# One shared pool for the transposed attention weights, a packed per-head tile, whole-row value products, and retimed stages

A Trainium2 kernel in Tile, reviewed for correctness before it was run.

## The reference

~~~python
import math
import jax, jax.numpy as jnp
from jax import lax
import numpy as np
D_MODEL = 1024
BATCH = 1
SEQ = 512
DEPTH = 2
CHUNK = 64
Q_BLOCK = 128
HEAD_DIM = 64
N_HEADS_DIFF = 4
DIFF_V_DIM = 2 * HEAD_DIM
N_HEADS_SB = 8
N_HEADS_FOX = 8
W_DIFF = N_HEADS_DIFF * DIFF_V_DIM
W_SB = N_HEADS_SB * HEAD_DIM
W_FOX = N_HEADS_FOX * HEAD_DIM
D_MIX = W_DIFF + W_SB + W_FOX
ROT_DIM = HEAD_DIM // 4
ROPE_THETA = 500000.0
NORM_EPS = 1e-6
IN_SPLITS = [W_DIFF, W_DIFF, W_DIFF, W_DIFF,
             W_SB, W_SB, W_SB, W_SB,
             W_FOX, W_FOX, W_FOX, W_FOX,
             N_HEADS_FOX]
D_IN = sum(IN_SPLITS)
kernel_name = "hybrid_diff_stickbreak_fox_block"
def rms_norm(x, gain):
    xf = x.astype(jnp.float32)
    y = xf * lax.rsqrt(jnp.mean(xf * xf, axis=-1, keepdims=True) + NORM_EPS)
    return (y * gain.astype(jnp.float32)).astype(x.dtype)
def rope_tables(seq):
    pos = jnp.arange(seq, dtype=jnp.float32)
    inv_freq = ROPE_THETA ** (-jnp.arange(0, ROT_DIM, 2, dtype=jnp.float32) / ROT_DIM)
    ang = pos[:, None] * inv_freq[None, :]
    return jnp.cos(ang), jnp.sin(ang)
def apply_partial_rope(t, cos, sin):
    rot, rest = t[..., :ROT_DIM], t[..., ROT_DIM:]
    r1, r2 = rot[..., :ROT_DIM // 2], rot[..., ROT_DIM // 2:]
    rot = jnp.concatenate([r1 * cos - r2 * sin, r2 * cos + r1 * sin], axis=-1).astype(t.dtype)
    return jnp.concatenate([rot, rest], axis=-1)
def diff_attention(q, k, v, lam, lambda_init, sub_gain):
    seq = q.shape[3]
    scale = q.shape[-1] ** -0.5
    chunk_id = jnp.arange(seq) // CHUNK
    outs = []
    for i in range(seq // Q_BLOCK):
        q0, q1 = i * Q_BLOCK, (i + 1) * Q_BLOCK
        s = jnp.einsum('bhcqd,bhckd->bhcqk', q[:, :, :, q0:q1], k[:, :, :, :q1]).astype(jnp.float32) * scale
        allowed = chunk_id[:q1][None, :] <= chunk_id[q0:q1][:, None]
        p = jax.nn.softmax(jnp.where(allowed, s, -jnp.inf), axis=-1)
        w = p[:, :, 0] - lam * p[:, :, 1]
        outs.append(jnp.einsum('bhqk,bhkd->bhqd', w, v[:, :, :q1].astype(jnp.float32)))
    o = jnp.concatenate(outs, axis=2)
    return rms_norm(o, sub_gain) * (1.0 - lambda_init)
def stick_breaking_attention(q, k, v):
    seq = q.shape[2]
    scale = q.shape[-1] ** -0.5
    pos = jnp.arange(seq)
    outs = []
    for i in range(seq // Q_BLOCK):
        q0, q1 = i * Q_BLOCK, (i + 1) * Q_BLOCK
        z = jnp.einsum('bhqd,bhkd->bhqk', q[:, :, q0:q1], k[:, :, :q1]).astype(jnp.float32) * scale
        strict = pos[:q1][None, :] < pos[q0:q1][:, None]
        log_keep = jnp.where(strict, jax.nn.log_sigmoid(-z), 0.0)
        log_rest = lax.cumsum(log_keep, axis=3, reverse=True) - log_keep
        a = jnp.where(strict, jnp.exp(jax.nn.log_sigmoid(z) + log_rest), 0.0)
        outs.append(jnp.einsum('bhqk,bhkd->bhqd', a, v[:, :, :q1].astype(jnp.float32)))
    return jnp.concatenate(outs, axis=2)
def forgetting_attention(q, k, v, cum_log_f):
    seq = q.shape[2]
    scale = q.shape[-1] ** -0.5
    pos = jnp.arange(seq)
    outs = []
    for i in range(seq // Q_BLOCK):
        q0, q1 = i * Q_BLOCK, (i + 1) * Q_BLOCK
        logits = jnp.einsum('bhqd,bhkd->bhqk', q[:, :, q0:q1], k[:, :, :q1]).astype(jnp.float32) * scale
        logits = logits + cum_log_f[:, :, q0:q1, None] - cum_log_f[:, :, None, :q1]
        causal = pos[:q1][None, :] <= pos[q0:q1][:, None]
        p = jax.nn.softmax(jnp.where(causal, logits, -jnp.inf), axis=-1)
        outs.append(jnp.einsum('bhqk,bhkd->bhqd', p, v[:, :, :q1].astype(jnp.float32)))
    return jnp.concatenate(outs, axis=2)
def hybrid_layer(x, w_in, f_bias, lam_vec, subln, w_out, g_pre, g_post, layer_idx, cos, sin):
    b, s, _ = x.shape
    dt = x.dtype
    h = rms_norm(x, g_pre)
    p = h @ w_in
    split_at = np.cumsum(IN_SPLITS)[:-1].tolist()
    qa, ka, va, ga, qs, ks, vs, gs, qf, kf, vf, gf, ff = jnp.split(p, split_at, axis=-1)
    def heads(t, n, d):
        return t.reshape(b, s, n, d).transpose(0, 2, 1, 3)
    def merge(t):
        return t.transpose(0, 2, 1, 3).reshape(b, s, -1).astype(dt)
    qa = apply_partial_rope(qa.reshape(b, s, N_HEADS_DIFF, 2, HEAD_DIM).transpose(0, 2, 3, 1, 4), cos, sin)
    ka = apply_partial_rope(ka.reshape(b, s, N_HEADS_DIFF, 2, HEAD_DIM).transpose(0, 2, 3, 1, 4), cos, sin)
    lambda_init = 0.8 - 0.6 * math.exp(-0.3 * layer_idx)
    lv = lam_vec.astype(jnp.float32)
    lam = jnp.exp(jnp.sum(lv[0] * lv[1])) - jnp.exp(jnp.sum(lv[2] * lv[3])) + lambda_init
    ya = merge(diff_attention(qa, ka, heads(va, N_HEADS_DIFF, DIFF_V_DIM), lam, lambda_init, subln))
    ya = ya * jax.nn.silu(ga)
    yb = merge(stick_breaking_attention(heads(qs, N_HEADS_SB, HEAD_DIM), heads(ks, N_HEADS_SB, HEAD_DIM),
                                        heads(vs, N_HEADS_SB, HEAD_DIM)))
    yb = yb * jax.nn.silu(gs)
    log_f = jax.nn.log_sigmoid((ff + f_bias).astype(jnp.float32)).transpose(0, 2, 1)
    cum_log_f = jnp.cumsum(log_f, axis=-1)
    yc = merge(forgetting_attention(heads(qf, N_HEADS_FOX, HEAD_DIM), heads(kf, N_HEADS_FOX, HEAD_DIM),
                                    heads(vf, N_HEADS_FOX, HEAD_DIM), cum_log_f))
    yc = yc * jax.nn.silu(gf)
    y = jnp.concatenate([ya, yb, yc], axis=-1) @ w_out
    return x + rms_norm(y, g_post)
def setup_inputs(seed: int = 0) -> dict:
    key = jax.random.key(seed)
    ks = jax.random.split(key, 8)
    x = jax.random.normal(ks[0], (BATCH, SEQ, D_MODEL), jnp.float32)
    w_in = jax.random.normal(ks[1], (DEPTH, D_MODEL, D_IN), jnp.float32) * D_MODEL ** -0.5
    forget_bias = jax.random.uniform(ks[2], (DEPTH, N_HEADS_FOX), jnp.float32, minval=1.0, maxval=4.0)
    diff_lambda = 0.1 * jax.random.normal(ks[3], (DEPTH, 4, HEAD_DIM), jnp.float32)
    diff_subln = 1.0 + 0.02 * jax.random.normal(ks[4], (DEPTH, DIFF_V_DIM), jnp.float32)
    w_out = jax.random.normal(ks[5], (DEPTH, D_MIX, D_MODEL), jnp.float32) * D_MIX ** -0.5
    pre_norm = 1.0 + 0.02 * jax.random.normal(ks[6], (DEPTH, D_MODEL), jnp.float32)
    post_norm = 1.0 + 0.02 * jax.random.normal(ks[7], (DEPTH, D_MODEL), jnp.float32)
    return {"x": x, "w_in": w_in, "forget_bias": forget_bias, "diff_lambda": diff_lambda,
            "diff_subln": diff_subln, "w_out": w_out, "pre_norm": pre_norm, "post_norm": post_norm}
def reference(x, w_in, forget_bias, diff_lambda, diff_subln, w_out, pre_norm, post_norm):
    cos, sin = rope_tables(x.shape[1])
    for l in range(DEPTH):
        x = hybrid_layer(x, w_in[l], forget_bias[l], diff_lambda[l], diff_subln[l], w_out[l],
                         pre_norm[l], post_norm[l], l, cos, sin)
    return x
_drawn_inputs = setup_inputs
def setup_inputs(seed=0):
    import zlib
    import numpy as np
    out = dict(_drawn_inputs(seed))
    spreads = {}
    factors = {'diff_subln': 10.127}
    for name, (base, spread) in spreads.items():
        noise = np.random.default_rng([zlib.crc32(name.encode()), seed]).standard_normal(out[name].shape)
        drawn = base * np.exp(spread * noise) if base else spread * noise
        out[name] = __import__('jax').numpy.asarray(drawn.astype(out[name].dtype))
    for name, factor in factors.items():
        out[name] = (out[name] * factor).astype(out[name].dtype)
    return out
~~~

## The kernel before

This version passed the check below.

~~~python
import math
from contextlib import ExitStack
import numpy as np
import concourse.bass as bass
import concourse.tile as tile
from concourse import mybir
from concourse._compat import with_exitstack
F32 = mybir.dt.float32
F32R = mybir.dt.float32r
BF16 = mybir.dt.bfloat16
AF = mybir.ActivationFunctionType
ALU = mybir.AluOpType
D = 1024
S = 512
DEPTH = 2
KC = D // 128
NT = S // 128
D_IN = 6152
EPS = 1e-6
BIG = 1e30
UW = 256
T2_BUFS = 8
FIRST_SPLIT = {0: -29000, 1: -27500, 2: 1335, 3: 4015}
CONST_COLS = {}
def host_consts():
    f = np.float32
    idx = np.arange(128)
    ident = np.eye(128, dtype=f)
    k, q = idx[None, :], idx[:, None]
    chunk = np.where(k // 64 <= q // 64, f(0), f(BIG)).astype(f)
    causal = np.where(k <= q, f(0), f(BIG)).astype(f)
    pos = np.arange(S, dtype=f)
    rot = 16
    inv = (f(500000.0) ** (-np.arange(0, rot, 2, dtype=f) / f(rot))).astype(f)
    ang = (pos[None, :] * inv[:, None]).astype(f)
    c, s = np.cos(ang).astype(f), np.sin(ang).astype(f)
    ct = np.ones((128, S), f)
    st = np.zeros((128, S), f)
    for b in (0, 64):
        ct[b:b + 8], ct[b + 8:b + 16] = c, c
        st[b:b + 8], st[b + 8:b + 16] = -s, s
    parts = [("ident", ident), ("chunk", chunk[:, ::-1]), ("causal", causal), ("rope", np.concatenate([ct, st], axis=1))]
    off = 0
    for n, a in parts:
        CONST_COLS[n] = (off, off + a.shape[1])
        off += a.shape[1]
    return np.ascontiguousarray(np.concatenate([a for _, a in parts], axis=1))
CONSTS = host_consts()
@with_exitstack
def hybrid_kernel(ctx, tc, x, w_in, forget_bias, diff_lambda, diff_subln, w_out, pre_norm, post_norm, consts, out):
    nc = tc.nc
    P = lambda name, bufs, **kw: ctx.enter_context(tc.tile_pool(name=name, bufs=bufs, **kw))
    PS = bass.MemoryType.PSUM
    const = P("const", 1)
    lay = P("lay", 1)
    raw_p = P("raw", 3)
    whl_p = P("whl", 4)
    qk_p = P("qk", 4)
    v_p = P("v", 2)
    o_p = P("o", 3)
    t2_p = P("t2", T2_BUFS)
    pt0_p = P("pT0", 2)
    pt1_p = P("pT1", 2)
    cb_p = P("cb", 2)
    cm_p = P("cm", 3)
    oj_p = P("oj", 1)
    t1_p = P("t1", 3)
    sm_p = P("sm", 3)
    pj_p = P("pj", 3, space=PS)
    s_p = P("s", 2, space=PS)
    pt_p = P("pt", 2, space=PS)
    ov_p = P("ov", 1, space=PS)
    dram = P("dram", 1, space=bass.MemoryType.DRAM)
    xs = dram.tile([S, D], F32, name="xs")
    cs = dram.tile([DEPTH, 8, S], F32, name="cs")
    C = {}
    def load_consts():
        t = C["masks"]
        nc.vector.memset(t[:, 128:512], 0.0)
        C["chunk"] = t[:, 0:512]
        C["causal"] = const.tile([128, 128], F32, name="c_causal")
        for nm, d in (("chunk", t[:, 0:128]), ("causal", C["causal"])):
            a, b = CONST_COLS[nm]
            nc.sync.dma_start(out=d, in_=consts[:, a:b])
    def load_ident():
        a, b = CONST_COLS["ident"]
        t = C["masks"] = const.tile([128, 640], F32, name="c_masks")
        C["ident"] = t[:, 512:640]
        C["first"] = t[:, 128:640]
        nc.sync.dma_start(out=C["ident"], in_=consts[:, a:b])
    def load_rope():
        a, b = CONST_COLS["rope"]
        C["rope"] = pt1_p.tile([128, 2, S], F32, name="rope", tag="pT1")
        nc.sync.dma_start(out=C["rope"], in_=consts[:, a:b])
    mhalf = const.tile([128, 1], F32, name="mhalf")
    const.tile([128, 24], F32, name="pad0")
    swap = [(j + 8) % 16 if j < 16 else j for j in range(32)]
    def small(name, n=1):
        return sm_p.tile([128, n], F32, name=name, tag=name)
    def t2(name, shape=None):
        return t2_p.tile(shape or [128, S], F32, name=name, tag="t2")
    def rstd_of(ss, scale, name):
        m = small("m" + name)
        nc.gpsimd.tensor_scalar(out=m, in0=ss, scalar1=scale, scalar2=EPS, op0=ALU.mult, op1=ALU.add)
        r = small("r" + name)
        nc.gpsimd.tensor_tensor(out=r, in0=m, in1=mhalf, op=ALU.pow)
        return r
    main, side = [], []
    now = [0.0]
    def do(cost, fn):
        main.append((now[0], 1, len(main), fn))
        now[0] += cost
    def at(t, fn):
        side.append((t, 0, len(side), fn))
    halves = []
    st_load = [0]
    st_split = [0]
    def add_in_unit(l, c0, extra=None):
        w = UW + (8 if extra is not None else 0)
        k0 = len(halves)
        for h in range(2):
            rows = w_in[l, h * 512:(h + 1) * 512]
            src = [(rows[:, c0:c0 + UW].rearrange("(k p) c -> p k c", p=128), 0, UW)]
            if extra is not None:
                src.append((rows[:, extra:extra + 8].rearrange("(k p) c -> p k c", p=128), UW, w))
            halves.append(dict(src=src, shape=[4, w], pool=whl_p, tag="whl", lead=9500 if h == 0 else 8000))
        return k0
    def add_v_unit(l, c0):
        k0 = len(halves)
        for h in range(4):
            src = w_in[l, h * 256:(h + 1) * 256, c0:c0 + S].rearrange("(k p) c -> p k c", p=128)
            halves.append(dict(src=[(src, 0, S)], shape=[2, S], pool=whl_p, tag="whl", lead=(9500, 8000, 5100, 3800)[h]))
        return k0
    def add_out_unit(l, kc0, half, pool, tag):
        src = w_out[l, kc0 * 128:(kc0 + 2) * 128, half * S:(half + 1) * S].rearrange("(k p) c -> p k c", p=128)
        halves.append(dict(src=[(src, 0, S)], shape=[2, S], pool=pool, tag=tag, lead=10833))
        return len(halves) - 1
    def load_to(k):
        while st_load[0] < min(k, len(halves)):
            h = halves[st_load[0]]
            h["raw"] = raw_p.tile([128] + h["shape"], F32, name="raw", tag="raw")
            for src, lo, hi in h["src"]:
                nc.sync.dma_start(out=h["raw"][:, :, lo:hi], in_=src)
            st_load[0] += 1
    def split_to(k):
        while st_split[0] < min(k, len(halves)):
            h = halves[st_split[0]]
            load_to(st_split[0] + 1)
            raw = h.pop("raw")
            hl = h["pool"].tile([128, 2] + h["shape"], F32R, name="hl", tag=h["tag"])
            nc.scalar.activation(out=hl[:, 0], in_=raw, func=AF.Copy)
            n = h["shape"][0]
            m = {"dve": 0, "both": n // 2}.get(h.get("lo"), n)
            for k in range(m):
                for c in range(0, h["shape"][1] // UW * UW, UW):
                    e = h["shape"][1] if c + 2 * UW > h["shape"][1] else c + UW
                    nc.gpsimd.tensor_tensor(out=hl[:, 1, k, c:e], in0=raw[:, k, c:e], in1=hl[:, 0, k, c:e].bitcast(F32),
                                            op=ALU.subtract)
            if m < n:
                nc.vector.tensor_tensor(out=hl[:, 1, m:n], in0=raw[:, m:n], in1=hl[:, 0, m:n].bitcast(F32),
                                        op=ALU.subtract)
            h["hl"] = hl
            st_split[0] += 1
            load_to(st_split[0] + 3)
    def mm3(ps, lh, ll, rh, rl, first, last):
        nc.tensor.matmul(out=ps, lhsT=lh, rhs=rh, start=first, stop=False)
        nc.tensor.matmul(out=ps, lhsT=lh, rhs=rl, start=False, stop=False)
        nc.tensor.matmul(out=ps, lhsT=ll, rhs=rh, start=False, stop=last)
    def proj_T(k0, c, hT, done):
        st = {}
        def go(q):
            if q == 0:
                st["ps"] = pj_p.tile([128, S], F32, name="pj", tag="pj")
            for kc in range(2 * q, 2 * q + 2):
                w = halves[k0 + kc // 4]["hl"][:, :, kc % 4, c * 128:(c + 1) * 128]
                h = hT()
                mm3(st["ps"], w[:, 0], w[:, 1], h[0][:, kc], h[1][:, kc], kc == 0, kc == KC - 1)
        for q in range(4):
            do(1296, lambda q=q: go(q))
        for t, fn in done(st):
            at(now[0] + t, fn)
    def proj_N(k0, w, tt, hT, done):
        st = {}
        sl = slice(tt * 128, (tt + 1) * 128)
        def go(q):
            if q == 0:
                st["ps"] = pj_p.tile([128, w], F32, name="pj", tag="pj")
            for kc in range(4 * q, 4 * q + 4):
                u = halves[k0 + kc // 4]["hl"][:, :, kc % 4, :]
                h = hT()
                mm3(st["ps"], h[0][:, kc, sl], h[1][:, kc, sl], u[:, 0], u[:, 1], kc == 0, kc == KC - 1)
        for q in range(2):
            do(1290, lambda q=q: go(q))
        for t, fn in done(st):
            at(now[0] + t, fn)
    def proj_V(k0, tt, hT, done):
        st = {}
        sl = slice(tt * 128, (tt + 1) * 128)
        def go(q):
            if q == 0:
                st["ps"] = pj_p.tile([128, S], F32, name="pj", tag="pj")
            h = hT()
            for kc in range(2 * q, 2 * q + 2):
                u = halves[k0 + q]["hl"][:, :, kc % 2]
                mm3(st["ps"], h[0][:, kc, sl], h[1][:, kc, sl], u[:, 0], u[:, 1], kc == 0, kc == KC - 1)
        for q in range(4):
            do(1296, lambda q=q: go(q))
        at(now[0], lambda: done(st["ps"]))
    def pre_norm_stages(st, tt, hT):
        def squares():
            ss = small("ss", 2)
            st["xn"] = [t2("xn") for _ in range(2)]
            nc.scalar.activation(out=st["xn"][0], in_=st["x"][0], func=AF.Square, accum_out=ss[:, 0:1])
            nc.vector.tensor_tensor_reduce(out=st["xn"][1], in0=st["x"][1], in1=st["x"][1], scale=1.0, scalar=D * EPS,
                                           op0=ALU.mult, op1=ALU.add, accum_out=ss[:, 1:2])
            ms = small("ms")
            nc.gpsimd.tensor_scalar(out=ms, in0=ss[:, 0:1], scalar1=ss[:, 1:2], scalar2=1.0 / D,
                                    op0=ALU.add, op1=ALU.mult)
            st["r"] = small("rpre")
            nc.gpsimd.tensor_tensor(out=st["r"], in0=ms, in1=mhalf, op=ALU.pow)
        def scale(h):
            nc.vector.scalar_tensor_tensor(out=st["xn"][h], in0=st["x"][h], scalar=st["r"], in1=st["g"][h],
                                           op0=ALU.mult, op1=ALU.mult)
        def turn(h):
            pt = pt_p.tile([128, 4, 128], F32, name="pt", tag="pt")
            for j in range(4):
                nc.tensor.transpose(out=pt[:, j], in_=st["xn"][h][:, j * 128:(j + 1) * 128], identity=C["ident"])
            ht = hT()
            hi = ht[0][:, 4 * h:4 * h + 4, tt * 128:(tt + 1) * 128]
            nc.scalar.activation(out=hi, in_=pt, func=AF.Copy)
            nc.vector.tensor_tensor(out=ht[1][:, 4 * h:4 * h + 4, tt * 128:(tt + 1) * 128],
                                    in0=pt, in1=hi.bitcast(F32), op=ALU.subtract)
        return squares, lambda: scale(0), lambda: scale(1), lambda: turn(0), lambda: turn(1)
    def load_layer(c, l):
        fb = lay.tile([128, 8], F32, name="fb", tag="fb")
        nc.sync.dma_start(out=fb, in_=forget_bias[l].partition_broadcast(128))
        lv = cb_p.tile([128, 4, 64], F32, name="lv", tag="cb")
        nc.sync.dma_start(out=lv, in_=diff_lambda[l].partition_broadcast(128))
        sb = lay.tile([128, 1], F32, name="sb", tag="sb")
        nc.sync.dma_start(out=sb, in_=diff_subln[l].unsqueeze(1))
        c.update(fb=fb, lv=lv, sb=sb)
    def layer_consts(c, l):
        lv = c["lv"]
        d = small("d", 2)
        lj = oj_p.tile([128, 2, 64], F32, name="lj", tag="oj")
        for j in range(2):
            nc.vector.tensor_tensor_reduce(out=lj[:, j], in0=lv[:, 2 * j], in1=lv[:, 2 * j + 1], scale=1.0,
                                           scalar=0.0, op0=ALU.mult, op1=ALU.add, accum_out=d[:, j:j + 1])
        e = small("e", 2)
        nc.scalar.activation(out=e, in_=d, func=AF.Exp)
        li = 0.8 - 0.6 * math.exp(-0.3 * l)
        c["nlam"] = nl = lay.tile([128, 1], F32, name="nlam", tag="nlam")
        nc.vector.scalar_tensor_tensor(out=nl, in0=e[:, 1:2], scalar=-li, in1=e[:, 0:1],
                                       op0=ALU.add, op1=ALU.subtract)
        c["sub"] = sub = lay.tile([128, 1], F32, name="sub", tag="sub")
        nc.vector.tensor_scalar(out=sub, in0=c["sb"], scalar1=1.0 - li, scalar2=None, op0=ALU.mult)
    def new_gain():
        t = qk_p.tile([128, 2, S], F32, name="gain", tag="kd")
        return [t[:, 0], t[:, 1]]
    def load_gain(g, src):
        for h, t in enumerate(g):
            nc.sync.dma_start(out=t, in_=src[h * S:(h + 1) * S].partition_broadcast(128))
    H = (slice(0, 64), slice(64, 128))
    def rope_stages(st, scale):
        def turn():
            ps = st["ps"]
            sh = t2("sh")
            nc.vector.stream_shuffle(out=sh, in_=ps, mask=swap)
            ra = t2("ra")
            nc.vector.scalar_tensor_tensor(out=ra, in0=ps, scalar=scale, in1=C["rope"][:, 0], op0=ALU.mult, op1=ALU.mult)
            nc.vector.scalar_tensor_tensor(out=sh, in0=sh, scalar=scale, in1=C["rope"][:, 1], op0=ALU.mult, op1=ALU.mult)
            nc.vector.tensor_tensor(out=ra, in0=ra, in1=sh, op=ALU.add)
            st["ps"] = ra
        return [(0, turn)]
    def qk_done(st, roped, scale, keep, part):
        sc = 1.0 if roped else scale
        def hi():
            st["d"] = d = qk_p.tile([128, 2, S], F32R, name=part + "d", tag=part + "d")
            for m in range(2):
                nc.scalar.activation(out=d[H[m], m], in_=st["ps"][H[m]], func=AF.Copy, scale=sc)
        def lo():
            d = st["d"]
            for m in range(2):
                nc.vector.scalar_tensor_tensor(out=d[H[1 - m], m], in0=st["ps"][H[m]], scalar=sc,
                                               in1=d[H[m], m].bitcast(F32), op0=ALU.mult, op1=ALU.subtract)
            keep[part] = d
            if part == "q":
                keep["s"] = w = qk_p.tile([128, 2, S], F32R, name="qs", tag="qs")
                for m in range(2):
                    nc.sync.dma_start(out=w[H[m]].bitcast(F32), in_=d[H[1 - m]].bitcast(F32))
        d = 2000 if roped else 0
        return (rope_stages(st, scale) if roped else []) + [(d, hi), (d + 796, lo)]
    def qk(s, pr, m, i):
        n = (i + 1) * 128
        for j, q in enumerate("qs"):
            nc.tensor.matmul(out=s[:, 0:n], lhsT=pr[q][:, m, i * 128:n], rhs=pr["k"][:, m, 0:n],
                             start=(j == 0), stop=(j == 1))
    def transposed(p, i, t, eng):
        n = (i + 1) * 128
        pt = pt_p.tile([128, S], F32, name="pt", tag="pt")
        for j in range(i + 1):
            nc.tensor.transpose(out=pt[:, j * 128:(j + 1) * 128], in_=p[:, j * 128:(j + 1) * 128], identity=C["ident"])
        src = pt[:, 0:n].rearrange("p (j c) -> p j c", c=128)
        if eng == "act":
            nc.scalar.activation(out=t, in_=src, func=AF.Copy)
        else:
            nc.vector.tensor_copy(t, src)
    def scores(st, pr, m, i, parts):
        n = (i + 1) * 128
        s = s_p.tile([128, S], F32, name="s", tag="s")
        qk(s, pr, m, i)
        st["p", m] = p = t2("p")
        least = 3e38
        for j, (c0, add) in enumerate(parts):
            c1 = c0 + add.shape[1]
            mn = small(f"mn{m}{j}")
            nc.vector.tensor_tensor_reduce(out=p[:, c0:c1], in0=s[:, c0:c1], in1=add, scale=1.0, scalar=least,
                                           op0=ALU.add, op1=ALU.min, accum_out=mn)
            least = mn
        st["mn", m] = least
    def exps(st, m, i):
        n = (i + 1) * 128
        st["su", m] = su = small(f"su{m}")
        p = st["p", m]
        nc.scalar.activation(out=p[:, 0:n], in_=p[:, 0:n], func=AF.Exp, bias=st["mn", m], scale=-1.0, accum_out=su)
    def step_a(t, c, h, i):
        n = (i + 1) * 128
        pr, v, oT, lc = c["pairs"][h], c["v"], c["o"], c["lc"]
        st = {}
        def combine():
            st["r0"] = r0 = small("r0")
            r1 = small("r1")
            rho = small("rho")
            nc.vector.reciprocal(out=r0, in_=st["su", 0])
            nc.vector.reciprocal(out=r1, in_=st["su", 1])
            nc.vector.scalar_tensor_tensor(out=rho, in0=st["su", 0], scalar=r1, in1=lc()["nlam"],
                                           op0=ALU.mult, op1=ALU.mult)
            p0, p1 = st["p", 0], st["p", 1]
            nc.vector.scalar_tensor_tensor(out=p0[:, 0:n], in0=p1[:, 0:n], scalar=rho, in1=p0[:, 0:n],
                                           op0=ALU.mult, op1=ALU.add)
        def turn():
            st["t"] = t = pt0_p.tile([128, 4, 128], F32, name="wT", tag="pT0")
            transposed(st["p", 0], i, t[:, 0:i + 1], "act")
        def av():
            o = ov_p.tile([128, 128], F32, name="ov", tag="ov")
            for j in range(i + 1):
                nc.tensor.matmul(out=o, lhsT=st["t"][:, j],
                                 rhs=v()[:, j, h * 128:(h + 1) * 128], start=(j == 0), stop=(j == i))
            st["on"] = on = t1_p.tile([128, 128], F32, name="on", tag="on")
            nc.vector.tensor_scalar(out=on, in0=o, scalar1=st["r0"], scalar2=None, op0=ALU.mult)
        def square():
            oj = oj_p.tile([128, 128], F32, name="oj", tag="oj")
            ss = small("ssa")
            nc.scalar.activation(out=oj, in_=st["on"], func=AF.Square, accum_out=ss)
            st["r"] = rstd_of(ss, 1.0 / 128, "sub")
        def norm():
            nc.scalar.activation(out=st["on"], in_=st["on"], func=AF.Copy, scale=st["r"])
        def back():
            pt = pt_p.tile([128, 128], F32, name="pt", tag="pt")
            nc.tensor.transpose(out=pt, in_=st["on"], identity=C["ident"])
            nc.vector.tensor_scalar(out=oT()[:, h, i * 128:(i + 1) * 128], in0=pt, scalar1=lc()["sub"],
                                    scalar2=None, op0=ALU.mult)
        for d, fn in ((0, lambda: scores(st, pr, 0, i, [(0, C["chunk"][:, 0:n][:, ::-1])])), (384, lambda: scores(st, pr, 1, i, [(0, C["chunk"][:, 0:n][:, ::-1])])),
                      (1077, lambda: exps(st, 0, i)), (1477, lambda: exps(st, 1, i)), (2486, combine), (4600, turn),
                      (7856, av), (8256, square), (9775, norm), (17029, back)):
            at(t + d, fn)
    def turned(c, pi, m, i):
        if i % 2 == 0:
            c["t", pi, i // 2, m] = (pt0_p if i == 0 else pt1_p).tile([128, i + 2, 256], F32, name="pT", tag=f"pT{i // 2}")
        return c["t", pi, i // 2, m][:, 0:i + 1, (i % 2) * 128:(i % 2 + 1) * 128]
    def pair_av(c, v, oT, pi, i, gated=False):
        ts = [c["t", pi, i // 2, m] for m in range(2)]
        o = ov_p.tile([128, 256], F32, name="ov", tag="ov")
        for j in range(i + 1):
            q0 = 128 if j == i else 0
            for m in range(2):
                col = (2 * pi + m) * 64
                nc.tensor.matmul(out=o[H[m], q0:256], lhsT=v[:, j, col:col + 64], rhs=ts[m][:, j, q0:256],
                                 start=(j == 0), stop=(j == i))
        d = oT[:, pi, (i - 1) * 128:(i + 1) * 128]
        if gated:
            nc.vector.tensor_tensor(out=d, in0=o, in1=d, op=ALU.mult)
        else:
            nc.vector.tensor_copy(d, o)
    def step_c(t, c, pi, i):
        n = (i + 1) * 128
        pr, v, oT = c["pairs"][pi], c["v"], c["o"]
        st = {}
        def bias(m):
            c["cb", m] = t = cb_p.tile([128, S], F32, name="cb", tag="cb")
            nc.scalar.dma_start(out=t, in_=c["cs"][2 * pi + m].partition_broadcast(128))
        def diag(m):
            st["cm", m] = t = cm_p.tile([128, 128], F32, name="cm", tag="cm")
            nc.gpsimd.tensor_tensor(out=t, in0=c["cb", m][:, n - 128:n], in1=C["causal"], op=ALU.add)
        def score(m):
            parts = [(0, c["cb", m][:, 0:n - 128])] if i else []
            scores(st, pr, m, i, parts + [(n - 128, st["cm", m])])
        def norm(m):
            r = small(f"rc{m}")
            nc.vector.reciprocal(out=r, in_=st["su", m])
            p = st["p", m]
            nc.scalar.activation(out=p[:, 0:n], in_=p[:, 0:n], func=AF.Copy, scale=r)
        def turn(m):
            transposed(st["p", m], i, turned(c, pi, m, i), "act" if m == 0 else "dve")
        for m in range(2):
            d = t + 784 * m
            if i == 0:
                at(d - (2500 if pi else 8000), lambda m=m: bias(m))
            at(d - (1000 if i == 0 else 2000), lambda m=m: diag(m))
            at(d, lambda m=m: score(m))
            at(d + 1029, lambda m=m: exps(st, m, i))
            at(d + 1900, lambda m=m: norm(m))
            at(d + 4261, lambda m=m: turn(m))
        if i % 2:
            at(t + 9959, lambda: pair_av(c, v(), oT(), pi, i))
    def step_b(t, c, pi, i):
        n = (i + 1) * 128
        pr, v, oT = c["pairs"][pi], c["v"], c["o"]
        st = {}
        def score(m):
            s = s_p.tile([128, S], F32, name="s", tag="s")
            qk(s, pr, m, i)
            st["s", m] = s
        def sig(m):
            s = st["s", m]
            st["sg", m] = sg = t2("sg")
            st["kp", m] = kp = t2("kp")
            nc.gpsimd.memset(sg[:, n - 1:n], 0.0)
            nc.scalar.activation(out=kp[:, 0:n], in_=s[:, 0:n], func=AF.Sigmoid, scale=-1.0)
            nc.scalar.activation(out=sg[:, 0:n - 1], in_=s[:, 0:n - 1], func=AF.Sigmoid)
        def scan(m):
            kp = st["kp", m]
            rv = kp[:, 0:n][:, ::-1]
            nc.vector.tensor_tensor_scan(out=rv, data0=rv, data1=C["first"][:, S - n:S][:, ::-1], initial=0.0,
                                         op0=ALU.mult, op1=ALU.max)
        def weigh(m):
            sg, kp = st["sg", m], st["kp", m]
            nc.vector.tensor_tensor(out=sg[:, 0:n - 1], in0=sg[:, 0:n - 1], in1=kp[:, 1:n], op=ALU.mult)
        def turn(m):
            transposed(st["sg", m], i, turned(c, pi, m, i), "act")
        for m in range(2):
            d = t + 600 * m
            at(d, lambda m=m: score(m))
            at(d + 186, lambda m=m: sig(m))
            at(d + 1400, lambda m=m: scan(m))
            at(d + 1899, lambda m=m: weigh(m))
            at(d + 5400, lambda m=m: turn(m))
        if i % 2:
            ta = max(t + 10900, c["gate"][pi])
            at(ta, lambda: pair_av(c, v(), oT(), pi, i, gated=True))
            if i == NT - 1:
                at(ta + 1200, lambda: c["cut"](pi))
    def decay(ff, lc, l):
        tt = t2("ff", [128, 5, 32])
        f, ab, ex, ln, lf = (tt[:, j] for j in range(5))
        nc.vector.tensor_tensor(out=f.rearrange("p (t h) -> p t h", h=8), in0=ff.rearrange("p (t h) -> p t h", h=8),
                                in1=lc["fb"].unsqueeze(1).to_broadcast([128, NT, 8]), op=ALU.add)
        nc.scalar.activation(out=ab, in_=f, func=AF.Abs)
        nc.scalar.activation(out=ex, in_=ab, func=AF.Exp, scale=-1.0)
        nc.scalar.activation(out=ln, in_=ex, func=AF.Ln, bias=1.0)
        nc.vector.scalar_tensor_tensor(out=lf, in0=f, scalar=0.0, in1=ln, op0=ALU.min, op1=ALU.subtract)
        return lf
    def decay_sum(lf, l):
        pt = pt_p.tile([8, S], F32, name="pt", tag="pt")
        for t in range(NT):
            nc.tensor.transpose(out=pt[:, t * 128:(t + 1) * 128], in_=lf[:, t * 8:(t + 1) * 8], identity=C["ident"])
        cum = cb_p.tile([8, S], F32, name="cum", tag="cb")
        nc.vector.tensor_tensor_scan(out=cum, data0=pt, data1=C["chunk"][0:8], initial=0.0, op0=ALU.add, op1=ALU.bypass)
        nc.sync.dma_start(out=cs[l], in_=cum)
    G = {"a": 0, "b": 2048, "c": 4096}
    W_STEP = [0.7, 0.9, 1.1, 1.3]
    W_STEP_B = [0.6, 0.95, 1.05, 1.4]
    def steps(fn, c, t0, span, w=W_STEP):
        t = t0
        for p in range(4):
            for i in range(NT):
                fn(t, c, p, i)
                t += span / 16 * w[i]
    uses = []
    def use(k, t):
        uses.append((k, t))
    def first_norm(L):
        def load(tt):
            st = L["st", tt]
            t = qk_p.tile([128, 2, S], F32, name="xl", tag="qd")
            nc.sync.dma_start(out=t.rearrange("p h c -> p (h c)"), in_=x[0, tt * 128:(tt + 1) * 128, :])
            st["x"] = [t[:, 0], t[:, 1]]
            st["g"] = L.get("g")
        def first_gain():
            row = pt1_p.tile([1, 2, S], F32, name="grow", tag="pT1")
            nc.sync.dma_start(out=row.rearrange("p h c -> p (h c)"), in_=pre_norm[0:1])
            one = t1_p.tile([1, 128], F32, name="one", tag="on")
            nc.vector.memset(one, 1.0)
            L["g"] = []
            for h in range(2):
                ps = s_p.tile([128, S], F32, name="s", tag="s")
                nc.tensor.matmul(out=ps, lhsT=one, rhs=row[:, h], start=True, stop=True)
                L["g"].append(ps)
        for tt in range(NT):
            L["st", tt] = {}
        t = -40000
        at(t, lambda: nc.vector.memset(mhalf, -0.5))
        at(t, first_gain)
        at(t, lambda: load(0))
        at(t, lambda: load_to(1))
        at(t, load_ident)
        at(t, lambda: L["st", 0].update(g=L["g"]))
        at(t, lambda: load_to(2))
        at(t, lambda: load(1))
        at(t, lambda: load(2))
        at(t, lambda: load_to(3))
        at(-20000, lambda: load(3))
        at(-19000, load_consts)
        S_ = [pre_norm_stages(L["st", tt], tt, L["hT"]) for tt in range(NT)]
        for t, tt, j in ((-30000, 0, 0), (-29900, 0, 1), (-29800, 0, 2), (-28000, 0, 3), (-27900, 0, 4), (-27000, 1, 0),
                         (-23000, 1, 1), (-22900, 1, 2), (1200, 2, 0), (1300, 1, 3), (1310, 1, 4),
                         (1330, 2, 1), (1340, 2, 2), (4000, 2, 3), (4010, 2, 4), (4020, 3, 0),
                         (6500, 3, 1), (6510, 3, 2), (11600, 3, 3), (11610, 3, 4)):
            at(t, S_[tt][j])
    def plan_layer(l, L):
        hT = L["hT"]
        t_start = now[0]
        lcd = {}
        lc = lambda: lcd
        at(t_start - 500 if l else -18000, lambda: load_layer(lcd, l))
        at(t_start + 15000, load_rope)
        ffd = {}
        prev = None
        ctxs = {}
        for g in ("a", "c", "b"):
            base = G[g]
            c = dict(pairs=[{} for _ in range(4)], lc=lc)
            st = {}
            c["v"] = lambda st=st: st["v"]
            c["o"] = lambda st=st: st["o"]
            c["cs"] = cs[l]
            t0 = now[0]
            at(t0, lambda st=st: st.update(v=v_p.tile([128, NT, 512], F32, name="v", tag="v")))
            if prev is not None:
                pst, pc, pg = prev
                at(t0, lambda pst=pst: pst.update(o=o_p.tile([128, 4, S], F32, name="o" + pg, tag="o")))
                steps(step_a if pg == "a" else step_c, pc, t0 + (3518 if pg == "a" else 3191), 50075 if pg == "a" else 46774)
            order = [(u, tt) for u in range(2) for tt in range(NT)]
            if g == "a":
                order = [(0, 0), (0, 1), (0, 2), (1, 0), (1, 1), (1, 2), (0, 3), (1, 3)]
            ks = []
            if g == "b":
                order = []
                kv = add_v_unit(l, base + 1024)
                for h in range(4):
                    use(kv + h, now[0] + 1296 * h)
                for tt in range(NT):
                    proj_V(kv, tt, hT, lambda ps, st=st, tt=tt: nc.scalar.activation(out=st["v"][:, tt], in_=ps, func=AF.Copy))
            for u in range(2 if g != "b" else 0):
                ks.append(add_in_unit(l, base + 1024 + u * UW, 6144 if g == "a" and u == 0 else None))
            seen = set()
            for u, tt in order:
                ex = g == "a" and u == 0
                w = UW + (8 if ex else 0)
                if u not in seen:
                    seen.add(u)
                    use(ks[u], now[0])
                    use(ks[u] + 1, now[0] + 1300)
                    if g == "a" and u == 1:
                        halves[ks[u]]["lead"], halves[ks[u] + 1]["lead"] = 7500, 6500
                def done(pst, u=u, tt=tt, ex=ex, st=st, w=w):
                    def ev():
                        nc.scalar.activation(out=st["v"][:, tt, u * UW:(u + 1) * UW], in_=pst["ps"][:, 0:UW],
                                             func=AF.Copy)
                        if ex:
                            if "ff" not in ffd:
                                ffd["ff"] = lay.tile([128, 32], F32, name="ff", tag="ff")
                            nc.vector.tensor_copy(ffd["ff"][:, tt * 8:(tt + 1) * 8], pst["ps"][:, UW:w])
                    return [(0, ev)]
                proj_N(ks[u], w, tt, hT, done)
            if g == "a":
                at(now[0] + 2000, lambda: layer_consts(lcd, l))
                at(now[0] + 5000, lambda: ffd.update(lf=decay(ffd["ff"], lcd, l)))
                at(now[0] + 9000, lambda: decay_sum(ffd["lf"], l))
            sc = 0.125 if g == "b" else -0.125
            for u in range(2):
                for part in ("q", "k"):
                    k0 = add_in_unit(l, base + u * UW + (512 if part == "k" else 0))
                    use(k0, now[0])
                    use(k0 + 1, now[0] + 2600)
                    if g == "a" and u == 0 and part == "q":
                        for h in range(2):
                            halves[k0 + h].update(lead=2500, lo="both")
                    if g == "b" and u == 0 and part == "q":
                        for h in range(2):
                            halves[k0 + h]["lead"] = (3800, 5100)[h]
                    for cc in range(2):
                        keep = c["pairs"][2 * u + cc]
                        if part == "q":
                            proj_T(k0, cc, hT, lambda pst, keep=keep: qk_done(pst, g == "a", sc, keep, "q"))
                        else:
                            proj_T(k0, cc, hT, lambda pst, keep=keep: qk_done(pst, g == "a", 1.0, keep, "k"))
            prev = (st, c, g)
            ctxs[g] = (st, c)
        t0 = now[0]
        st_b, c_b, _ = prev
        at(t0, lambda: st_b.update(o=o_p.tile([128, 4, S], F32, name="ob", tag="o")))
        ys = {}
        n_y = [0]
        def ychunk():
            n = n_y[0]
            n_y[0] += 1
            if n < 2:
                if n == 0:
                    ys["t"] = v_p.tile([128, 2, 2, S], F32R, name="yv", tag="v")
                return ys["t"][:, n]
            return qk_p.tile([128, 2, S], F32R, name="yq", tag=("qd", "qs", "kd")[(n - 2) % 3])
        def cut(g, j):
            o = ctxs[g][0]["o"]
            y = ychunk()
            nc.scalar.activation(out=y[:, 0], in_=o[:, j], func=AF.Copy)
            nc.gpsimd.tensor_tensor(out=y[:, 1], in0=o[:, j], in1=y[:, 0].bitcast(F32), op=ALU.subtract)
            ys[g, j] = y
        c_b["gate"] = [t0 + 5184 * (j + 1) + 2500 for j in range(4)]
        c_b["cut"] = lambda j: cut("b", j)
        steps(step_b, c_b, t0 - 5000, 60000, W_STEP_B)
        for g in ("b", "a", "c"):
            ost = ctxs[g][0]
            for u in range(2):
                k0 = add_in_unit(l, G[g] + 1536 + u * UW)
                use(k0, now[0])
                use(k0 + 1, now[0] + 2600)
                for cc in range(2):
                    j = 2 * u + cc
                    def done(pst, g=g, j=j, ost=ost):
                        def times(a):
                            o = ost["o"]
                            nc.vector.tensor_tensor(out=o[:, j], in0=pst["ps"], in1=a, op=ALU.mult)
                        def sig(out):
                            nc.scalar.activation(out=out, in_=pst["ps"], func=AF.Sigmoid)
                        def gate():
                            pst["sg"] = t2("gs")
                            sig(pst["sg"])
                        if g == "b":
                            return [(0, gate), (1000, lambda: times(pst["sg"]))]
                        return [(300, lambda: times(ost["o"][:, j])), (800, lambda: sig(pst["ps"])),
                                (1700, lambda: times(ost["o"][:, j])), (2800, lambda: cut(g, j))]
                    proj_T(k0, cc, hT, done)
        row = {"a": 0, "b": 4, "c": 8}
        order = [("a", 0), ("a", 2), ("c", 0), ("c", 2), ("b", 0), ("b", 2)]
        acc = {}
        for u, (g, j0) in enumerate(order):
            k = add_out_unit(l, row[g] + j0, 0, whl_p, "whl")
            use(k, now[0])
            for jj in range(2):
                for tt in range(NT) if (u, jj) == (5, 1) else (3, 0, 1, 2):
                    def go(u=u, g=g, j=j0 + jj, jj=jj, tt=tt, k=k):
                        if u == 0 and jj == 0:
                            acc[tt] = (pj_p if tt < 3 else s_p).tile([128, S], F32, name="acc",
                                                                    tag="pj" if tt < 3 else "s")
                        y, w = ys[g, j], halves[k]["hl"]
                        sl = slice(tt * 128, (tt + 1) * 128)
                        mm3(acc[tt], y[:, 0, sl], y[:, 1, sl], w[:, 0, jj], w[:, 1, jj],
                            u == 0 and jj == 0, u == 5 and jj == 1)
                    do(648, go)
                    if u == 5 and jj == 1:
                        def ev(tt=tt):
                            if tt % 2 == 0:
                                L["yh"] = pt1_p.tile([128, 2, S], F32, name="y0", tag="pT1")
                            L["y0", tt] = t = L["yh"][:, tt % 2]
                            L["ss", tt] = ss = small(f"pss{tt}", 2)
                            nc.scalar.activation(out=t2("sq"), in_=acc[tt], func=AF.Square, accum_out=ss[:, 0:1])
                            nc.vector.tensor_tensor(out=t, in0=acc[tt], in1=gains["post"][0], op=ALU.mult)
                            nc.gpsimd.tensor_scalar(out=ss[:, 0:1], in0=ss[:, 0:1], scalar1=1.0 / D, scalar2=EPS,
                                                    op0=ALU.mult, op1=ALU.add)
                        at(now[0], ev)
        gains = {}
        def new_post():
            t = qk_p.tile([128, 2, S], F32, name="gain", tag="qs")
            gains["post"] = [t[:, 0], t[:, 1]]
            load_gain(gains["post"], post_norm[l])
        at(now[0] - 9000, new_post)
        N = None
        if l + 1 < DEPTH:
            nx = {}
            def new_hT():
                nx["hT"] = [lay.tile([128, KC, S], F32R, name=f"hT{j}", tag=f"hT{j}") for j in range(2)]
                gains["pre"] = new_gain()
                load_gain(gains["pre"], pre_norm[l + 1])
            at(now[0] - 7000, new_hT)
            N = dict(hT=lambda: nx["hT"])
        w1 = []
        for u, (g, j0) in enumerate(order):
            k = add_out_unit(l, row[g] + j0, 1, *((o_p, "o") if u < 3 else (v_p, "v") if u == 3 else (whl_p, "whl")))
            halves[k]["lo"] = "dve"
            w1.append(k)
            use(k, now[0] - (10000 if u < 3 else 3494) + u * 1300)
        for tt in range(NT):
            sl = slice(tt * 128, (tt + 1) * 128)
            st = {}
            def go(u, tt=tt, sl=sl, st=st):
                if u == 0:
                    st["ps"] = pj_p.tile([128, S], F32, name="pj", tag="pj")
                    st["x"] = []
                    for h in range(2):
                        xt = t2("xt")
                        nc.sync.dma_start(out=xt, in_=(x[0] if l == 0 else xs)[sl, h * S:(h + 1) * S])
                        st["x"].append(xt)
                g, j0 = order[u]
                w = halves[w1[u]]["hl"]
                for jj in range(2):
                    y = ys[g, j0 + jj]
                    mm3(st["ps"], y[:, 0, sl], y[:, 1, sl], w[:, 0, jj], w[:, 1, jj],
                        u == 0 and jj == 0, u == 5 and jj == 1)
            for u in range(6):
                do(1296, lambda u=u, go=go: go(u))
            def square(tt=tt, st=st):
                ss = L["ss", tt]
                st["z"] = [L["y0", tt], t2("z")]
                nc.scalar.activation(out=t2("sq"), in_=st["ps"], func=AF.Square, accum_out=ss[:, 1:2])
                nc.vector.tensor_tensor(out=st["z"][1], in0=st["ps"], in1=gains["post"][1], op=ALU.mult)
                m = small("mpost")
                nc.gpsimd.tensor_scalar(out=m, in0=ss[:, 1:2], scalar1=1.0 / D, scalar2=ss[:, 0:1],
                                        op0=ALU.mult, op1=ALU.add)
                st["r"] = r = small("rpost")
                nc.gpsimd.tensor_tensor(out=r, in0=m, in1=mhalf, op=ALU.pow)
            def add(tt=tt, st=st, sl=sl):
                for h in range(2):
                    xt = st["x"][h]
                    nc.vector.scalar_tensor_tensor(out=xt, in0=st["z"][h], scalar=st["r"], in1=xt,
                                                   op0=ALU.mult, op1=ALU.add)
                    nc.sync.dma_start(out=(xs if l + 1 < DEPTH else out[0])[sl, h * S:(h + 1) * S], in_=xt)
                st["g"] = gains.get("pre")
            t = now[0]
            at(t, square)
            at(t + 1867, add)
            if N is not None:
                for d, fn in zip((2500, 4500, 4600, 7551, 8326), pre_norm_stages(st, tt, N["hT"])):
                    at(t + d, fn)
        return N
    h0 = {}
    def first_hT():
        h0["hT"] = [lay.tile([128, KC, S], F32R, name=f"hT{j}", tag=f"hT{j}") for j in range(2)]
    at(-30000, first_hT)
    at(-29950, lambda: lay.tile([128, 32], F32, name="pad1", tag="pad1"))
    L = dict(hT=lambda: h0["hT"])
    FIRST_LO = {0: "both", 1: "both"}
    first_norm(L)
    for l in range(DEPTH):
        L = plan_layer(l, L)
    limit = float("inf")
    for k, t in reversed(uses):
        limit = FIRST_SPLIT.get(k, min(limit, t - halves[k]["lead"]))
        at(limit, lambda k=k: split_to(k + 1))
    for k, e in FIRST_LO.items():
        halves[k]["lo"] = e
    with tc.manual_schedule():
        for _, _, _, fn in sorted(main + side, key=lambda e: e[:3]):
            fn()
_INS = ['x', 'w_in', 'forget_bias', 'diff_lambda', 'diff_subln', 'w_out', 'pre_norm', 'post_norm']
_OUTS = [((1, 512, 1024), 'float32')]
def kernel(**inputs):
    import numpy as _np
    import concourse.bacc as _bacc
    import concourse.tile as _tile
    from concourse import mybir as _mybir
    from concourse.bass_utils import run_bass_kernel_spmd as _run
    nc = _bacc.Bacc("TRN2", target_bir_lowering=False, num_devices=1)
    arrays, args = {}, []
    for name in _INS + ["consts"]:
        a = _np.ascontiguousarray(CONSTS if name == "consts" else inputs[name])
        arrays[f"in_{name}_dram"] = a
        args.append(nc.dram_tensor(f"in_{name}_dram", a.shape, _mybir.dt.from_np(a.dtype), kind="ExternalInput").ap())
    for i, (shape, dtype) in enumerate(_OUTS):
        dt = _mybir.dt.from_np(_np.dtype(dtype))
        args.append(nc.dram_tensor(f"out_{i}_dram", shape, dt, kind="ExternalOutput").ap())
    with _tile.TileContext(nc) as tc:
        hybrid_kernel(tc, *args)
    r = _run(nc, [arrays], core_ids=[0])
    got = tuple(r.results[0][f"out_{i}_dram"] for i in range(len(_OUTS)))
    return got[0]
~~~

## The change

The two pools for transposed probabilities become one pool, `pT`, with two slots. Each head of a pair now packs all four query blocks into one `[128, 13 * 128]` tile, with key block j of query block i at column `128*i + 384*j`. The value product for a head pair then runs once over the full 512-column PSUM bank, instead of twice over 256 columns, and is evacuated in one instruction. Stage offsets are shifted to suit, and the post-norm gain load moves to the scalar DMA queue and is issued earlier.

~~~diff
--- before.py
+++ after.py
@@ -58,10 +58,9 @@
     qk_p = P("qk", 4)
     v_p = P("v", 2)
     o_p = P("o", 3)
     t2_p = P("t2", T2_BUFS)
-    pt0_p = P("pT0", 2)
-    pt1_p = P("pT1", 2)
+    pt_w = P("pT", 2)
     cb_p = P("cb", 2)
     cm_p = P("cm", 3)
     oj_p = P("oj", 1)
     t1_p = P("t1", 3)
@@ -89,9 +88,9 @@
         C["first"] = t[:, 128:640]
         nc.sync.dma_start(out=C["ident"], in_=consts[:, a:b])
     def load_rope():
         a, b = CONST_COLS["rope"]
-        C["rope"] = pt1_p.tile([128, 2, S], F32, name="rope", tag="pT1")
+        C["rope"] = pt_w.tile([128, 2, S], F32, name="rope", tag="pT")
         nc.sync.dma_start(out=C["rope"], in_=consts[:, a:b])
     mhalf = const.tile([128, 1], F32, name="mhalf")
     const.tile([128, 24], F32, name="pad0")
     swap = [(j + 8) % 16 if j < 16 else j for j in range(32)]
@@ -256,11 +255,11 @@
         nc.vector.tensor_scalar(out=sub, in0=c["sb"], scalar1=1.0 - li, scalar2=None, op0=ALU.mult)
     def new_gain():
         t = qk_p.tile([128, 2, S], F32, name="gain", tag="kd")
         return [t[:, 0], t[:, 1]]
-    def load_gain(g, src):
+    def load_gain(g, src, eng=nc.sync):
         for h, t in enumerate(g):
-            nc.sync.dma_start(out=t, in_=src[h * S:(h + 1) * S].partition_broadcast(128))
+            eng.dma_start(out=t, in_=src[h * S:(h + 1) * S].partition_broadcast(128))
     H = (slice(0, 64), slice(64, 128))
     def rope_stages(st, scale):
         def turn():
             ps = st["ps"]
@@ -338,9 +337,9 @@
             p0, p1 = st["p", 0], st["p", 1]
             nc.vector.scalar_tensor_tensor(out=p0[:, 0:n], in0=p1[:, 0:n], scalar=rho, in1=p0[:, 0:n],
                                            op0=ALU.mult, op1=ALU.add)
         def turn():
-            st["t"] = t = pt0_p.tile([128, 4, 128], F32, name="wT", tag="pT0")
+            st["t"] = t = pt_w.tile([128, 4, 128], F32, name="wT", tag="pT")
             transposed(st["p", 0], i, t[:, 0:i + 1], "act")
         def av():
             o = ov_p.tile([128, 128], F32, name="ov", tag="ov")
             for j in range(i + 1):
@@ -364,21 +363,21 @@
                       (1077, lambda: exps(st, 0, i)), (1477, lambda: exps(st, 1, i)), (2486, combine), (4600, turn),
                       (7856, av), (8256, square), (9775, norm), (17029, back)):
             at(t + d, fn)
     def turned(c, pi, m, i):
-        if i % 2 == 0:
-            c["t", pi, i // 2, m] = (pt0_p if i == 0 else pt1_p).tile([128, i + 2, 256], F32, name="pT", tag=f"pT{i // 2}")
-        return c["t", pi, i // 2, m][:, 0:i + 1, (i % 2) * 128:(i % 2 + 1) * 128]
-    def pair_av(c, v, oT, pi, i, gated=False):
-        ts = [c["t", pi, i // 2, m] for m in range(2)]
-        o = ov_p.tile([128, 256], F32, name="ov", tag="ov")
-        for j in range(i + 1):
-            q0 = 128 if j == i else 0
+        if i == 0:
+            c["t", pi, m] = pt_w.tile([128, 13 * 128], F32, name="pT", tag="pT")
+        d = c["t", pi, m][:, i * 128:(i + 1) * 128]
+        return bass.AP(tensor=d.tensor, offset=d.offset, ap=[d.ap[0], [384, i + 1], [1, 128]])
+    def pair_av(c, v, oT, pi, gated=False):
+        ts = [c["t", pi, m] for m in range(2)]
+        o = ov_p.tile([128, S], F32, name="ov", tag="ov")
+        for j in range(NT):
             for m in range(2):
                 col = (2 * pi + m) * 64
-                nc.tensor.matmul(out=o[H[m], q0:256], lhsT=v[:, j, col:col + 64], rhs=ts[m][:, j, q0:256],
-                                 start=(j == 0), stop=(j == i))
-        d = oT[:, pi, (i - 1) * 128:(i + 1) * 128]
+                nc.tensor.matmul(out=o[H[m], j * 128:S], lhsT=v[:, j, col:col + 64],
+                                 rhs=ts[m][:, j * 512:j * 384 + 512], start=(j == 0), stop=(j == NT - 1))
+        d = oT[:, pi]
         if gated:
             nc.vector.tensor_tensor(out=d, in0=o, in1=d, op=ALU.mult)
         else:
             nc.vector.tensor_copy(d, o)
@@ -409,11 +408,11 @@
             at(d - (1000 if i == 0 else 2000), lambda m=m: diag(m))
             at(d, lambda m=m: score(m))
             at(d + 1029, lambda m=m: exps(st, m, i))
             at(d + 1900, lambda m=m: norm(m))
-            at(d + 4261, lambda m=m: turn(m))
-        if i % 2:
-            at(t + 9959, lambda: pair_av(c, v(), oT(), pi, i))
+            at(d + (5700 if i == 0 else 4700), lambda m=m: turn(m))
+        if i == NT - 1:
+            at(t + 7200, lambda: pair_av(c, v(), oT(), pi))
     def step_b(t, c, pi, i):
         n = (i + 1) * 128
         pr, v, oT = c["pairs"][pi], c["v"], c["o"]
         st = {}
@@ -444,13 +443,12 @@
             at(d + 186, lambda m=m: sig(m))
             at(d + 1400, lambda m=m: scan(m))
             at(d + 1899, lambda m=m: weigh(m))
             at(d + 5400, lambda m=m: turn(m))
-        if i % 2:
-            ta = max(t + 10900, c["gate"][pi])
-            at(ta, lambda: pair_av(c, v(), oT(), pi, i, gated=True))
-            if i == NT - 1:
-                at(ta + 1200, lambda: c["cut"](pi))
+        if i == NT - 1:
+            ta = max(t + 8500, c["gate"][pi])
+            at(ta, lambda: pair_av(c, v(), oT(), pi, gated=True))
+            at(ta + 2000, lambda: c["cut"](pi))
     def decay(ff, lc, l):
         tt = t2("ff", [128, 5, 32])
         f, ab, ex, ln, lf = (tt[:, j] for j in range(5))
         nc.vector.tensor_tensor(out=f.rearrange("p (t h) -> p t h", h=8), in0=ff.rearrange("p (t h) -> p t h", h=8),
@@ -486,9 +484,9 @@
             nc.sync.dma_start(out=t.rearrange("p h c -> p (h c)"), in_=x[0, tt * 128:(tt + 1) * 128, :])
             st["x"] = [t[:, 0], t[:, 1]]
             st["g"] = L.get("g")
         def first_gain():
-            row = pt1_p.tile([1, 2, S], F32, name="grow", tag="pT1")
+            row = pt_w.tile([1, 2, S], F32, name="grow", tag="pT")
             nc.sync.dma_start(out=row.rearrange("p h c -> p (h c)"), in_=pre_norm[0:1])
             one = t1_p.tile([1, 128], F32, name="one", tag="on")
             nc.vector.memset(one, 1.0)
             L["g"] = []
@@ -538,9 +536,9 @@
             at(t0, lambda st=st: st.update(v=v_p.tile([128, NT, 512], F32, name="v", tag="v")))
             if prev is not None:
                 pst, pc, pg = prev
                 at(t0, lambda pst=pst: pst.update(o=o_p.tile([128, 4, S], F32, name="o" + pg, tag="o")))
-                steps(step_a if pg == "a" else step_c, pc, t0 + (3518 if pg == "a" else 3191), 50075 if pg == "a" else 46774)
+                steps(step_a if pg == "a" else step_c, pc, t0 + (5000 if pg == "a" else 3191), 48600 if pg == "a" else 46774)
             order = [(u, tt) for u in range(2) for tt in range(NT)]
             if g == "a":
                 order = [(0, 0), (0, 1), (0, 2), (1, 0), (1, 1), (1, 2), (0, 3), (1, 3)]
             ks = []
@@ -660,9 +658,9 @@
                     do(648, go)
                     if u == 5 and jj == 1:
                         def ev(tt=tt):
                             if tt % 2 == 0:
-                                L["yh"] = pt1_p.tile([128, 2, S], F32, name="y0", tag="pT1")
+                                L["yh"] = pt_w.tile([128, 2, S], F32, name="y0", tag="pT")
                             L["y0", tt] = t = L["yh"][:, tt % 2]
                             L["ss", tt] = ss = small(f"pss{tt}", 2)
                             nc.scalar.activation(out=t2("sq"), in_=acc[tt], func=AF.Square, accum_out=ss[:, 0:1])
                             nc.vector.tensor_tensor(out=t, in0=acc[tt], in1=gains["post"][0], op=ALU.mult)
@@ -672,10 +670,10 @@
         gains = {}
         def new_post():
             t = qk_p.tile([128, 2, S], F32, name="gain", tag="qs")
             gains["post"] = [t[:, 0], t[:, 1]]
-            load_gain(gains["post"], post_norm[l])
-        at(now[0] - 9000, new_post)
+            load_gain(gains["post"], post_norm[l], nc.scalar)
+        at(now[0] - 12000, new_post)
         N = None
         if l + 1 < DEPTH:
             nx = {}
             def new_hT():
@@ -729,9 +727,9 @@
             t = now[0]
             at(t, square)
             at(t + 1867, add)
             if N is not None:
-                for d, fn in zip((2500, 4500, 4600, 7551, 8326), pre_norm_stages(st, tt, N["hT"])):
+                for d, fn in zip((2500, 4500, 4600, 8500, 9275), pre_norm_stages(st, tt, N["hT"])):
                     at(t + d, fn)
         return N
     h0 = {}
     def first_hT():
~~~

## The check

The check is the build for the chip, then a run in the instruction-level simulator with its race detector on. The run must end, and the outputs must be finite and agree with the reference within bounds. The ways it can end:

A. it passes
B. a data race: two accesses to the same memory (SBUF, PSUM or DRAM) that nothing orders, a PSUM bank conflict among them
C. a semaphore race: a wait that different increments can meet, or an increment or clear that is not ordered with a wait and can change what the wait sees
D. deadlock or hang: instructions wait on each other for ever, whether the build finds the cycle, the simulator stops, or the run times out
E. NaN or inf turns up in an output or on the way
F. wrong values: finite, but they differ from the reference by more than the check allows
G. a read of memory that was never written or still holds another tile's data, or an access out of bounds
H. the build refuses the kernel: no space, an operand or instruction that the hardware rules do not allow, or a check of the builder such as low-precision accumulation
I. the chip stops the program with an error

## The review, before the run

**Packed layout.** `turned` writes block (j, i) at `i*128 + 384*j`.
- j=0 fills 0–511, j=1 fills 512–895, j=2 fills 1024–1279 and j=3 fills 1536–1663. Nothing overlaps, and the last element is 1663 of 1664.
- `pair_av` reads `ts[m][:, j*512:j*384 + 512]`, which is 0–511, 512–895, 1024–1279 and 1536–1663. Every column read was written, and the gaps are never read.
- The widths 512−128j match `o[H[m], j * 128:S]`.
- The hand-built AP keeps `d.ap[0]` as the partition dim, and its later steps stay inside the row.

**PSUM.** `ov` is `[128, S]` fp32, exactly one bank. The bank count stays 3+2+2+1 = 8.
- The j=0 matmul starts over all 512 columns, and later ones accumulate on sub-ranges. The two heads write partitions 0–63 and 64–127. By the PSUM page of the Trainium skill, a start clears bits only in the quadrants written, so the interleaved groups are safe.
- A stop that covers only the tail columns was already present.

**`pT` slots (2).**
- Rope is last read at the start of phase c (Tc), and the first `wT` comes at Tc+9600.
- A `wT` lives from t+4600 to t+7856. Steps are 2126, 2734, 3341 and 3949 apart, so at most two are live.
- The last step_a `av` is at Tc+57507. The first step_c turn is at Tc+62112+8891.
- step_c, from pair base T: turns run from T+5700 to T+13377, `pair_av` is at T+15093, and the next pair's first turn is at T+17393.
- step_b: turns run from T+5400 to T+15750, `pair_av` is at T+18250 or the gate, and the next turn is at T+20400. The gates are always earlier.
- The `y0` tiles come long after the last step_b product. Their last read is at the next layer's start +1867, and the rope load is at +15000.

**`t1` slots (3).** `on` lives 9173, but steps 0→3 of a pair span only 8201, so VectorE stalls at T+16057 until the transpose in `back` at T+17029. The old span of 8450 stalled as well.
- Among the `step_a` stages, new TensorE work in the window is the next pair's first turn (T+16750) and a score (T+17010).
- ScalarE is also stuck, in `square`, so that turn holds one `pt` slot. The other was freed by work at T+13080, and both `s` slots were read before the stall.
- TensorE therefore reaches `back`, and there is no cycle. The shorter window at T+12716–13080 also closes.

**`t2` slots (8).** step_c holds at most 6. At a layer end, the later `turn` keeps both `xn` live past the next tile's end. Two `xt`, two new `xt`, two `xn`, `z` and `sq` make 8.

**`hT` order.** With turns at 8500 and 9275, tile 2 is finished at the next layer's start +1499 and read from +5160. Tile 3 is finished at +9275 and read from +15480.

**Other reuse.** The `cut` calls keep their former order, so `ychunk` tags do not move. The `qs` tag holds three y chunks and the post gain, four slots in all. `new_post` at −12000 runs after all b scores. The gated product reads `o[:, pi]` after `times` has written it.

**SBUF space.** This place deserves the least trust. Per partition, with 32-byte padding:
- const 3200, lay 33152, raw 12672, whl 33792, qk 49152
- v 16384, o 24576, t2 16384, pT 13312, cb 4096
- cm 1536, oj 512, t1 1536, sm 2400

The sum is 212704. The Trainium skill's SBUF page leaves 224−16 KiB, which is about 208 KiB (about 212,800 bytes), so about 100 bytes remain. The old total was 1024 less. A full 16-block tile would not have fitted; 13 blocks does.

**Numerics.** The products and their accumulation order are unchanged.

Chances: A 83%, B 2%, C 1%, D 5%, E 1%, F 2%, G 1%, H 5%, I 0%.

Forecast: A

## The result

The version passed the check. It also gave the right result on a Trainium2 chip.

## Why

The change is risky because two slots now serve everything that used four, and because one packed tile per head replaces two plain ones. The run passed and the chip result was right. The reasons below come from counting in the code.

**Packed tile.** `turned` places block (j, i) at `i*128 + 384*j` through `ap=[d.ap[0], [384, i + 1], [1, 128]]`.
- Key block 0 fills columns 0–511, block 1 fills 512–895, block 2 fills 1024–1279 and block 3 fills 1536–1663.
- `rhs=ts[m][:, j*512:j*384 + 512]` reads exactly those runs. Columns 896–1023 and 1280–1535 are never written and never read.
- Had the read stayed 512 wide for j = 1, it would have taken unwritten columns (not run).
- The AP never steps past column 1663 of a 1664-column row, so it stays inside its tile.

**Accumulation in `ov`.** The j = 0 matmul starts over all 512 columns, and later ones add to `o[H[m], j * 128:S]`.
- The two heads write partitions 0–63 and 64–127, which are different quadrants, so neither start clears the other's bits.
- A start on every j would have replaced columns 128–511 by the j = 1 product instead of adding to them (not run).
- Each output column still sums the same key blocks in the same order as before.

**Two `pT` slots.** One head pair fills both, so a pair's product has to come early enough relative to the next pair's first turns.
- In `step_c`, from pair base T, the product stands at T+15093 and the next pair's first turn at T+17394.
- In `step_b` the product is at T+18250 and the next turn at T+20400.
- With the old 9959 kept, the `step_c` product would stand at T+17852, after that turn. The ScalarE copy in the turn would then wait for the slot, while TensorE could still go on to the product. By reading, that is a stall rather than a cycle (not run).
- By the count of `pt` buffers, a cycle appears once the product stands after T+18440, where the next pair's third turn asks for a third `pt` buffer. TensorE would wait there for ScalarE, and ScalarE for the product, which comes later in TensorE's own order (not run).

**Other users of `pT`.**
- Rope is last read at the start of phase c, and the first `wT` is written 9600 later.
- A `wT` lives 3256 and the shortest two consecutive steps span 4860, so at most two are live.
- The `y0` tiles are last read 1867 into the next layer, and `load_rope` comes at 15000.

**`on` tiles.** Three slots serve tiles that live 9173, while steps 0 to 3 of a pair span 8201.
- VectorE, in `av` of step 3 at T+16057, waits for the transpose in `back` of step 0 at T+17029.
- TensorE can reach that transpose, since `pt` and `s` each have a free slot. The earlier version passed with the same wait, at a span of 8450.

**Later pre-norm turns.** Moving them to 8500 and 9275 raises the `t2` peak to exactly 8, the number of slots. Tile 2 of `hT` is complete 1499 into the next layer and read from 5160. Tile 3 is complete at 9275 and read from 15480.

**Space.** The tiles add up to 212704 bytes per partition against about 212,800. A full 16-block tile would have taken 3072 more and not fitted (not run).

**Not settled.** All times are planned offsets, which fix the code order under `manual_schedule`. No trace shows which waits were taken, how long they lasted, or whether the kernel became faster.

## On a chip

A simulator pass leaves open the real engine timing. Two engines meeting in one PSUM bank and quadrant, which the chip reports instead of arbitrating (the PSUM page of the Trainium skill), is among the races that the check looks for. The chip run of this version gave the right result, which answers that for that run only; nothing shown gives its timing or repeats it.

## The review in hindsight

The forecast was right. The deciding steps were matching the written runs to the read runs ("Every column read was written, and the gaps are never read"), placing each product before the next pair's first turn, and summing the space to 212704 against about 212,800.

Two steps were thinner than they look. The hand-built AP was closed on shape alone ("its later steps stay inside the row"). Whether the framework orders its writes against the later reads, and ties them to the tile's slot, was assumed. The code only shows that it carries `d.tensor` and `d.offset`, and the pass with the race detector on supplied the rest.

The slot argument listed times but did not say which engine waits for a `pT` slot. In the turns the first write is a ScalarE or VectorE copy, so a late product first costs a stall. It becomes a cycle once TensorE is itself held up before the product, as by exhausted `pt` buffers.

## What to carry to other kernels

When pools are merged, list every user of the new tag with its first write and last read in code order, and check that the last reader of a slot comes before the next claim, or can at least be reached while the claimant waits. When a tile is packed by a hand-built access pattern, write out the written and the read column runs side by side, and check that no read touches a gap. Sum the space per partition before enlarging a tile: here about 100 bytes remained.
